# A change to a kernel

A Trainium2 kernel in raw Bass. Each change is traced through the code before it is run; then its result is given, and at the end why.

## The inputs

From the reference program:

~~~python
D_MODEL = 1024
BATCH = 1
SEQ = 512
DEPTH = 2
GRID_W = 64
CTX_LEN = 256
N_MIXERS = 4
GROUP_W = D_MODEL // N_MIXERS
MIX_W = N_MIXERS * GROUP_W
HEAD_DIM = 64
N_FOURIER = GROUP_W // HEAD_DIM
N_DIFF = GROUP_W // HEAD_DIM
DIFF_QK = HEAD_DIM // 2
DIFF_V = HEAD_DIM
N_NA = GROUP_W // HEAD_DIM
NA_KH_MAX = 8
NA_KW = 16
N_GMLP = GROUP_W // HEAD_DIM
CHUNK = 128
D_FF = 2816
CONV_W = 3
ROPE_BASE = 10000.0
Q_BLOCK = 128
EPS = 1e-6
IN_W = GROUP_W + 3 * GROUP_W + 3 * GROUP_W + 2 * GROUP_W
A_HEADS = 8
A_KV_HEADS = 2
A_HEAD_DIM = 64
A_WIDTH = A_HEADS * A_HEAD_DIM
IDX_HEADS = 8
IDX_DIM = 32
TOPK_MAX = 256
ROPE_THETA = 500000.0
ROPE_FRACTION = 4
SC_WIDTH = 512
SC_CONV = 3
RW_HEADS = 8
RW_HEAD_DIM = 64
RW_WIDTH = RW_HEADS * RW_HEAD_DIM
RW_W_LORA = 64
RW_A_LORA = 64
RW_G_LORA = 128
RW_IN = 3 * RW_WIDTH + RW_W_LORA + RW_A_LORA + RW_G_LORA
RW_GN_EPS = 64e-5
N_BRANCH = 3
BRANCH_WIDTH = 512
FFN_CONV = 3
RMS_EPS = 1e-6
POS_OFFSET_MAX = 4096
N_IN = sum(IN_SIZES)
def setup_inputs(seed=0):
    out = dict(first_inputs(seed))
    for name, value in second_inputs(seed + 1).items():
        if name != "x":
            out[name + "_2"] = value
    return out
def setup_inputs(seed=0):
    import zlib
    import numpy as np
    out = dict(_drawn_inputs(seed))
    spreads = {}
    factors = {'g_mix': 4.42,
     'g_ffn': 3.213,
     'diff_qn': 8.0,
     'diff_kn': 8.0,
     'diff_subln': 19.977,
     'na_qn': 8.0,
     'na_kn': 8.0,
     'na_rpb': 44.782,
     'gmlp_norm': 7.207,
     'gmlp_b': 7.324,
     'ffn_conv_b': 3.436,
     'b_gate_2': 7.65,
     'rw_k_k_2': 197.639,
     'rw_ln_w_2': 40.448,
     'rw_ln_b_2': 36.51,
     'norm_ffn_2': 13.396,
     'norm_final_2': 23.195,
     'norm_mix_2': 2.927,
     'rw_r_k_2': 3.626}
    for name, (base, spread) in spreads.items():
        noise = np.random.default_rng([zlib.crc32(name.encode()), seed]).standard_normal(out[name].shape)
        drawn = base * np.exp(spread * noise) if base else spread * noise
        out[name] = jnp.asarray(drawn.astype(out[name].dtype))
    for name, factor in factors.items():
        out[name] = (out[name] * factor).astype(out[name].dtype)
    return out
~~~

## The kernel

This version passes the check below. Parts that the changes do not touch are left out, as marked.

~~~python
from contextlib import ExitStack
import math
import numpy as np
import concourse.bass as bass
from concourse import mybir
F32 = mybir.dt.float32
F32R = mybir.dt.float32r
I32 = mybir.dt.int32
ALU = mybir.AluOpType
ACT = mybir.ActivationFunctionType
AX = mybir.AxisListType.X
MUL, ADD, SUB, MAXO, MINO = ALU.mult, ALU.add, ALU.subtract, ALU.max, ALU.min
P = 128
TL, TC = 512, 256
NEG = -1.0e30
# ... lines 16 to 31 left out
def chunk_masks():
# ... lines 33 to 39 left out
    return {k: v.astype(np.float32) for k, v in out.items()}
def constant_columns():
    cd, sd = dft(64, 0.125)
    parts = {"ident": np.eye(P, dtype=np.float32), "b32": block_ones(32, 1 / 32), "b64": block_ones(64, 1 / 64),
             "ones": np.full((P, P), 1 / 1024, np.float32), "bd64": block_ones(64, 1.0),
             "rot1": rope_swap(32, 16), "rotA": rope_swap(64, 8), "rotI": rope_swap(32, 4)}
    for name, d in (("cd", cd), ("sd", -sd)):
        m = np.zeros((P, P), np.float32)
        m[:64, :64] = d
        m[64:, 64:] = d
        parts[name] = m
    parts.update(chunk_masks())
    t = np.arange(P)
    parts["tri"] = np.where(t[None, :] <= t[:, None], 0.0, NEG).astype(np.float32)
# ... lines 54 to 56 left out
    parts["win"] = np.tile(np.where(win, 0.0, NEG).astype(np.float32), (2, 1))
    freqs = (10000.0 ** (-np.arange(8, dtype=np.float32) / 8)).astype(np.float32)
    n = np.arange(TL)
    ang = np.concatenate([(n // 64).astype(np.float32)[:, None] * freqs, (n % 64).astype(np.float32)[:, None] * freqs], 1)
    parts["cos1"] = np.tile(np.cos(ang).T.astype(np.float32), (8, 1))
    parts["sin1"] = np.tile(np.sin(ang).T.astype(np.float32), (8, 1))
    for name, period, half in (("invA", 64, 8), ("invI", 32, 4)):
        inv = (np.float32(500000.0) ** (-np.arange(half, dtype=np.float32) * np.float32(2.0) / np.float32(2 * half)))
        col = np.zeros((P, 1), np.float32)
        for i in range(P):
            if i % period < 2 * half:
                col[i, 0] = inv[i % period % half]
# ... lines 69 to 74 stand in the diff
    reset[:, ::64] = 0.0
    parts["reset"] = reset
    at, cols = {}, 0
    for k, v in parts.items():
        at[k] = (cols, v.shape[1])
        cols += v.shape[1]
    return np.concatenate(list(parts.values()), 1), at
# ... lines 82 to 91 left out
for _name, _n in (("b_ada", 96), ("g_mix", 16), ("g_ffn", 16), ("diff_qn", 2), ("diff_kn", 2), ("diff_subln", 2),
# ... lines 93 to 102 left out
    def up(self, *point):
        self.count += 1
        assert self.value.setdefault(point, self.count) == self.count, point
        return self.sem, 1
    def at(self, *point):
        return self.sem, self.value[point] if Counting.over else self.value.get(point, 0)
# ... lines 109 to 115 left out
    def wait_ge(self, *pairs):
        for sem, value in pairs:
            if self.seen.get(sem.name, 0) < value:
                self.seen[sem.name] = value
                self.e.wait_ge(sem, value)
def program(nc, d):
    ctx = ExitStack()
    with ctx:
# ... lines 124 to 126 left out
        def signal(name):
            signals[name] = Signal(sem(name))
            return signals[name]
        def sb(name, shape, dt=F32):
            return ctx.enter_context(nc.sbuf_tensor(name, shape, dt))
        def overlay(*specs):
            with ExitStack() as c:
                return [c.enter_context(nc.sbuf_tensor(name, shape, dt)) for name, shape, dt in specs]
        cst = sb("cst", [P, CONST.shape[1]])
        vec = sb("vec", [P, NVEC])
        ring = sb("ring", [P, 3, 2048])
        XL, XC = sb("XL", [P, 8, TL]), sb("XC", [P, 8, TC])
        small = sb("small", [P, 1240])
        AR = 24300
        HL, ar, HC, ringb = overlay(("HL", [P, 8, TL], F32), ("ar", [P, AR], F32), ("HC", [P, 8, TC], F32),
                                    ("ringb", [P, 2, 2048], F32))
        _, WH, WL = overlay(("hole_w", [P, 4096 + AR], F32), ("WH", [P, 3, 1024], F32R), ("WL", [P, 3, 1024], F32R))
        FH, FL, AH, AL, ftmp = overlay(("FH", [P, 6144], F32R), ("FL", [P, 6144], F32R), ("AH", [P, 5376], F32R),
                                       ("AL", [P, 5376], F32R), ("ftmp", [P, 4608], F32))
        _, GH, GL, BH, BL, gtmp = overlay(("hole_g", [P, 14336], F32), ("GH", [P, 8, TL], F32R), ("GL", [P, 8, TL], F32R),
# ... lines 147 to 153 left out
        def C(name):
            a, n = CONST_AT[name]
            return cst[:, a:a + n]
        def vc(name, i, n=1):
            a, m = VEC[name]
            assert i + n <= m
            return vec[:, a + i:a + i + n]
        def bank(i):
            return ps[:, i, :]
# ... lines 163 to 170 stand in the diff
            return (small[:, o:o + 96].rearrange("p (j s) -> p j s", s=2), small[:, o + 96:o + 112].rearrange("p (j s) -> p j s", s=2),
                    small[:, o + 112:o + 128].rearrange("p (j s) -> p j s", s=2))
        in_const, in_vec, in_x, in_ctx, in_cond, in_lam, in_rpb, in_pos, out_sem = (
            sem(n) for n in ("in_const", "in_vec", "in_x", "in_ctx", "in_cond", "in_lam", "in_rpb", "in_pos", "out"))
        ring_in = [sem(f"ring{i}") for i in range(5)]
        ring_at, ring_state = {}, {}
        def landed(key):
            return (ring_in[ring_at[key][0]], ring_at[key][1]) if key in ring_at else (ring_in[0], 0)
        def ring_buf(key, n):
            i = ring_at[key][0] if key in ring_at else 0
            return ring[:, i, 0:n] if i < 3 else ringb[:, i - 3, 0:n]
        def load(e, w, key, src, n, until, slots=(0, 1, 2, 3, 4)):
            while ring_state["turn"] % 5 not in slots:
                ring_state["turn"] += 1
            i = ring_state["turn"] % 5
            ring_state["turn"] += 1
            ring_state[i, "n"] += 16
            ring_at[key] = (i, ring_state[i, "n"])
            w.wait_ge(*(s.at(*p) for s, p in ring_state[i, "until"]))
            ring_state[i, "until"] = until
            dst = ring_buf(key, n)
            if len(src.shape) == 3:
                dst = dst.rearrange("p (o f) -> p o f", o=src.shape[1])
            e.dma_start(dst, src).then_inc(ring_in[i], 16)
        sum_mm, mod_mm, lin_mm, stat_mm, rot_mm, qk_mm, turn_mm, pv_mm, loc_mm, sub_mm, fed = (
# ... lines 196 to 209 stand in the diff
                for g in list(flight):
                    if next(g, None) is None:
                        flight.remove(g)
                if u is not None and next(u, None) is not None:
# ... lines 214 to 223 left out
        def scalar_squares(e, w, tag, k, segs, buf, nbuf, *ready):
            for i, (x, _, n, _) in enumerate(segs):
                if square_by_act(k, i):
# ... lines 227 to 230 left out
                    e.activation(buf(s)[:, 0:n], x[:, k, :], ACT.Square).then_inc(*sq_a.up(tag, k, i))
        def gpsimd_squares(e, w, tag, k, segs, buf, nbuf, *ready):
            for i, (x, _, n, _) in enumerate(segs):
                if not square_by_act(k, i):
# ... lines 235 to 238 left out
                    e.tensor_tensor(buf(s)[:, 0:n], x[:, k, :], x[:, k, :], MUL).then_inc(*sq_g.up(tag, k, i))
        def tensor_squares(e, w, tag, k, segs, buf, *ready):
            for i, (x, _, n, _) in enumerate(segs):
                w.wait_ge((sq_a if square_by_act(k, i) else sq_g).at(tag, k, i), *ready)
                e.matmul(bank(6 + i)[:, 0:n], C("ones"), buf(k * len(segs) + i)[:, 0:n], start=k == 0,
                         stop=k == 7).then_inc(*sum_mm.up(tag, k, i))
        def scalar_inverse_root(e, w, tag, segs, r, *ready):
            for i, (_, _, n, _) in enumerate(segs):
                w.wait_ge(sum_mm.at(tag, 7, len(segs) - 1), *ready)
                e.activation(r(i)[:, 0:n], bank(6 + i)[:, 0:n], ACT.Ln, bias=C("e6")).then_inc(*norm_a.up("ln", tag, i))
                w.wait_ge(norm_a.at("ln", tag, i))
                e.activation(r(i)[:, 0:n], r(i)[:, 0:n], ACT.Exp, scale=-0.5).then_inc(*norm_a.up("inv", tag, i))
        def sync_start(e, w):
            e.dma_start(cst[:, :], d["const"]).then_inc(in_const, 16)
            e.dma_start(vec[:, :], d["vecs"]).then_inc(in_vec, 16)
            e.dma_start(XL[:, :, :], d["xT"]).then_inc(in_x, 16)
            e.dma_start(XC[:, :, :], d["ctxT"]).then_inc(in_ctx, 16)
            e.dma_start(small[:, 0:16], d["cond"]).then_inc(in_cond, 16)
# ... lines 257 to 302 stand in the diff
            return [(in_x, 16), (in_ctx, 16), (in_const, 16)] if l == 0 else [res_v.at(0, "ffn", 7, 0)]
        def vector_mix_norm(e, w, l):
            lv = lamv[:, 128 * l:128 * l + 128].rearrange("p (a b c) -> p a b c", a=2, b=2)
# ... lines 306 to 310 left out
            for k in range(8):
                w.wait_ge(norm_a.at("inv", (l, "mix"), 0))
                if k >= 3:
                    w.wait_ge(h_a.at(l, k - 3, 0))
# ... lines 315 to 320 left out
            e.tensor_scalar(tiny[:, 86:87], vc("diff_subln", l), 1.0 - lam_init, None, MUL).then_inc(*lam_v.up(l, "subl"))
        def lam_exp(l):
            return norm_a.at("lam", l)
        def gpsimd_mix_norm(e, w, l):
            for k in range(8):
                w.wait_ge(norm_a.at("inv", (l, "mix"), 1))
                if k >= 2:
                    w.wait_ge(h_a.at(l, k - 2, 1))
                u = ar[:, 23808 + 256 * (k % 1):24064] if k % 2 == 0 else tmp1(2)[:, 512:768]
                e.tensor_tensor(u, XC[:, k, :], tmp1(1)[:, 0:256], MUL).then_inc(*u_g.up((l, "mix"), k, 1))
        def scalar_mix_norm(e, w, l):
            MOD, GM, _ = mods(l)
            scalar_inverse_root(e, w, (l, "mix"), mix_segs(l), tmp1, *mix_x_ready(l))
            w.wait_ge(lam_v.at(l, "dot"))
            e.activation(tiny[:, 82:84], tiny[:, 80:82], ACT.Exp).then_inc(*norm_a.up("lam", l))
            w.wait_ge(mod_v.at(l, "g_mix"))
            for k in range(8):
                for i, (_, h, n, s) in enumerate(mix_segs(l)):
                    w.wait_ge((u_g if i else u_v).at((l, "mix"), k, i))
                    u = tmp1(2 + k % 3)[:, 0:512] if i == 0 else ar[:, 23808:24064] if k % 2 == 0 else tmp1(2)[:, 512:768]
                    e.activation(h[:, k, :], u, ACT.Identity, scale=GM[:, k, s:s + 1],
                                 bias=MOD[:, k, s:s + 1]).then_inc(*h_a.up(l, k, i))
# ... lines 343 to 378 left out
        def tensor_project(e, w, l):
# ... lines 380 to 387 left out
            def unit(p, kind, gi, j, parts):
                wt = ring_buf(("in", l, kind), 2048)
                w.wait_ge(landed(("in", l, kind)))
                if kind in COL:
                    for a in parts:
                        pr = slot_for(p, a)
                        for b in range(2):
                            t = a + b
                            h = HL[:, :, t * 128:t * 128 + 128] if t < 4 else HC[:, :, (t - 4) * 128:(t - 3) * 128]
                            for k in range(8):
                                w.wait_ge(h_a.at(l, k, 0), h_a.at(l, k, 1))
# ... lines 399 to 404 left out
                for k in range(8):
                    w.wait_ge(h_a.at(l, k, 0), h_a.at(l, k, 1))
# ... lines 407 to 416 left out
                w.wait_ge(head_a.at("sq", l, p))
                if p:
                    w.wait_ge(head_a.at("ln", l, max(q for q in range(p) if proj_units(l)[q][0] not in (*COL, "u"))))
# ... lines 420 to 423 left out
                if kind[0] == "d":
                    yield 1
                    yield 1
                    w.wait_ge(head_v.at(l, p), norm_a.at("inv", (l, "mix"), 1))
                    if p:
                        w.wait_ge(rot_v.at(l, p - 1, "sin"))
                    e.matmul(bank(6), C("rot1"), PF[:, BASE[kind] + j, 0:512], start=True, stop=True).then_inc(*rot_mm.up(l, p))
            pipeline([unit(p, *u) for p, u in enumerate(proj_units(l))])
        def vector_project(e, w, l):
            def unit(p, kind, gi, j, parts):
# ... lines 434 to 443 left out
                w.wait_ge(head_a.at("inv", l, p), lin_v.at(l, p))
                e.scalar_tensor_tensor(out=x, in0=x, scalar=gain, in1=tmp1(2 + p % 3)[:, 0:n], op0=MUL,
                                       op1=MUL).then_inc(*head_v.up(l, p))
                if kind[0] == "d":
# ... lines 448 to 451 left out
                    e.tensor_tensor(u, bank(6), C("sin1"), MUL).then_inc(*rot_v.up(l, p, "sin"))
                    w.wait_ge(rot_v.at(l, p, "sin"), rot_g.at(l, p))
                    e.tensor_tensor(PF[:, c, 0:512], PF[:, c, 0:512], u, ADD).then_inc(*rot_v.up(l, p, "out"))
            pipeline([unit(p, *u) for p, u in enumerate(proj_units(l))])
        def scalar_project(e, w, l):
            turns = proj_turns(l)
            def unit(p, kind, gi, j, parts):
                if kind in COL:
                    for a in parts:
                        w.wait_ge(lin_mm.at(l, p, a))
                        e.activation(PT[:, a:a + 2, COL[kind]:COL[kind] + 256],
                                     two(turns.index((p, a)) % 2).rearrange("p (b c) -> p b c", b=2)[:, :, 0:256],
                                     ACT.Gelu_apprx_tanh if kind == "gv" else ACT.Copy).then_inc(*lin_a.up(l, p, a))
# ... lines 465 to 467 left out
                if kind == "u":
                    w.wait_ge(lin_mm.at(l, p, 0))
                    e.activation(PF[:, c, 0:n], two(turns.index((p, 0)) % 2)[:, 0:n], ACT.Gelu_apprx_tanh).then_inc(*lin_a.up(l, p, 0))
# ... lines 471 to 473 left out
                e.activation(sq, PF[:, c, 0:n], ACT.Square).then_inc(*head_a.up("sq", l, p))
# ... lines 475 to 477 left out
                e.activation(sq, two(2)[:, 0:n], ACT.Ln, bias=C("e6")).then_inc(*head_a.up("ln", l, p))
                w.wait_ge(head_a.at("ln", l, p))
                e.activation(sq, sq, ACT.Exp, scale=-0.5).then_inc(*head_a.up("inv", l, p))
            pipeline([unit(p, *u) for p, u in enumerate(proj_units(l))])
        def gpsimd_project(e, w, l):
            def unit(p, kind, gi, j, parts):
# ... lines 484 to 491 left out
                e.tensor_tensor(x, x, C("cos1"), MUL).then_inc(*rot_g.up(l, p))
# ... lines 493 to 502 left out
        def scores_taken(l, u, c):
            jt, hh, qi, kind, sort = att_units(l)[u]
            if sort == "na" and kind == "lat":
                return [soft_v.at(l, u, "bias"), soft_a.at(l, u, "ctx")]
            return [soft_a.at(l, u, "exp", c)]
        def beside_items(l):
            tts = list(range(6 if l == 0 else 4))
            out = [("stat", tts[i:i + 2]) for i in range(0, len(tts), 2)]
# ... lines 511 to 520 stand in the diff
            for x, it in enumerate(beside_items(l)):
                do(x, it)
                for _ in range(1 if l == 0 else 3):
                    yield 1
        def sync_attend(e, w, l):
            last = len(att_units(l)) - 1
            w.wait_ge(h_read(l))
            e.dma_start(TB, d["rpb"][l]).then_inc(in_rpb, 16)
            load(e, w, ("ws", l), d["gmlp_wsT"][l], 512, [(loc_mm, (l, "gm", 1, (4, 6) if l == 0 else (0, 4)))])
            load(e, w, ("fc", l, 0), d["four_l"][0], 2048, [(loc_mm, (l, "fc", 0, 1))])
            load(e, w, ("fs", l, 0), d["four_l"][1], 2048, [(loc_mm, (l, "fs", 0, 1))])
# ... lines 532 to 538 stand in the diff
            units, turns = att_units(l), soft_turns(l)
            items = beside_items(l)
            def unit(u, jt, hh, qi, kind, sort):
                qc = qi * 128 + (512 if kind == "ctx" else 0)
# ... lines 543 to 547 left out
                for c in range(2 if sort == "diff" else 1):
                    t = turns.index((u, c))
                    w.wait_ge(qm_g.at(l, u // 4, sort), pf_ready(l, ki, jt))
# ... lines 551 to 561 left out
                w.wait_ge(soft_v.at(l, u, "w") if sort == "diff" else soft_a.at(l, u, "w"))
                if u:
                    w.wait_ge(wt_v.at(l, u - 1), *([wt_a.at(l, u - 1)] if att_units(l)[u - 1][3] == "lat" else []))
                else:
                    w.wait_ge(head_a.at("ln", l, unit_of(l, "nk", 1)))
                for b in range(nb):
                    mm = e.transpose(two(2)[:, b * 128:b * 128 + 128], e_[:, b * 128:b * 128 + 128], C("ident"))
# ... lines 569 to 572 left out
                w.wait_ge(wt_v.at(l, u), *([wt_a.at(l, u)] if kind == "lat" else []))
                w.wait_ge(pv_a.at(l, u - 1) if u else rot_v.at(l, unit_of(l, "dk", 1), "sin"))
                for x, b in enumerate(vb):
                    w.wait_ge(pt_ready(l, vk, b))
                    mm = e.matmul(bank(6)[p0:p0 + 64, 0:128], PT[:, b, col + h * 64:col + h * 64 + 64],
                                  tmp1(3)[:, x * 128:x * 128 + 128], start=x == 0, stop=x == nb - 1)
                mm.then_inc(*pv_mm.up(l, u))
            def item(x, it):
                if it[0] == "stat":
                    return
# ... lines 583 to 590 stand in the diff
                    wt = ring_buf(("ws", l), 512)
                    w.wait_ge(landed(("ws", l)))
                    for g in (2 * f, 2 * f + 1):
                        for t in range(a, b):
                            w.wait_ge(loc_v.at(l, "v", t))
                            r0 = g % 2 * 64
                            mm = e.matmul(pr[r0:r0 + 64, (t - a) * 128:(t - a) * 128 + 128], PT[:, t, 768 + g * 64:768 + g * 64 + 64],
                                          wt[:, g * 128:g * 128 + 128], start=True, stop=True)
                else:
                    op, part, f = it
                    tts, n, _ = four(l, part)
                    if op == "fp":
                        w.wait_ge(loc_a.at(l, "fc", part, f), loc_v.at(l, "fs", part, f, "out"))
                        e.matmul(pr[:, 0:n], C("cd"), LB[:, 0:n], start=True, stop=False)
                        mm = e.matmul(pr[:, 0:n], C("sd"), LB[:, 512:512 + n], start=False, stop=True)
                    else:
                        key, off = ((op, l, 0), 0) if part == 0 else (("fc", l, 1), 0 if op == "fc" else 512)
                        wt = ring_buf(key, 2048 if part == 0 else 1024)
                        w.wait_ge(landed(key))
                        for x, t in enumerate(tts):
                            w.wait_ge(pt_ready(l, "f", t))
                            mm = e.matmul(pr[:, 0:n], PT[:, t, f * 128:f * 128 + 128], wt[:, off + x * n:off + x * n + n],
# ... lines 613 to 616 left out
            for j in (2, 3):
                w.wait_ge(sub_a.at(l, j, "sq"))
                w.wait_ge(*(scores_taken(l, *turns[j - 4])))
                mm = e.matmul(two(j - 2)[:, 0:512], C("b64"), tmp1(j)[:, 0:512], start=True, stop=True)
                if n > 512:
                    mm = e.matmul(two(j - 2)[:, 512:n], C("b64"), tmp1(j)[:, 512:n], start=True, stop=True)
                mm.then_inc(*sub_mm.up(l, j))
        def vector_attend(e, w, l):
# ... lines 625 to 628 left out
            e.tensor_tensor(TB2, TB2, C("win").rearrange("p (o x) -> p o x", o=1).to_broadcast([P, 60, 64]), ADD).then_inc(*tb_v.up(l))
# ... lines 630 to 632 left out
            def peak(u, c, src, scale):
                s = stat(u, c)
                e.tensor_reduce(s[:, 0:1], src, AX, MAXO).then_inc(*soft_v.up(l, u, "max", c))
                w.wait_ge(soft_v.at(l, u, "max", c))
                e.tensor_scalar(s[:, 1:2], s[:, 0:1], -scale, None, MUL).then_inc(*soft_v.up(l, u, "peak", c))
            def inverse(u, c):
                s = stat(u, c)
                w.wait_ge(soft_a.at(l, u, "exp", c))
                e.reciprocal(s[:, 3:4], s[:, 2:3]).then_inc(*soft_v.up(l, u, "inv", c))
            def unit(u, jt, hh, qi, kind, sort):
# ... lines 643 to 657 left out
                else:
                    pr = two(turns.index((u, 0)) % 2)
                    w.wait_ge(qk_mm.at(l, u, 0))
                    if kind == "lat":
# ... lines 662 to 665 left out
                        w.wait_ge(soft_v.at(l, u, "bias"), soft_a.at(l, u, "ctx"))
# ... lines 667 to 678 left out
            def item(x, it):
                if it[0] == "stat":
                    for t in it[1]:
                        w.wait_ge(loc_g.at(l, t))
                        e.tensor_reduce(rs[:, t, :], LB[:, 256 * (t % 4):256 * (t % 4) + 256].rearrange("p (g c) -> p g c", g=4), AX,
                                        ADD).then_inc(*loc_v.up(l, "sum", t))
                        w.wait_ge(loc_v.at(l, "sum", t))
                        e.tensor_scalar(rs[:, t, :], rs[:, t, :], 1 / 64, None, MUL).then_inc(*loc_v.up(l, "mean", t))
                    for t in it[1]:
                        v3 = PT[:, t, 768:1024].rearrange("p (g c) -> p g c", g=4)
                        w.wait_ge(loc_a.at(l, "inv", t))
# ... lines 690 to 699 stand in the diff
                    _, f, (a, b) = it
                    k, n = b - a, (b - a) * 128
                    u = LB[:, 0:n]
                    bs = bsr[:, (2 * l + f) * 128:(2 * l + f) * 128 + 128].rearrange("p (o x) -> p o x", o=1).to_broadcast([P, k, 128])
                    w.wait_ge((in_lam, 32))
                    e.scalar_tensor_tensor(out=u.rearrange("p (a x) -> p a x", a=k), in0=bank(7)[:, 0:n].rearrange("p (a x) -> p a x", a=k),
                                           scalar=vc("gmlp_norm", 2 * l + f), in1=bs, op0=MUL, op1=ADD).then_inc(*loc_v.up(l, *it, "out"))
# ... lines 707 to 709 left out
                op, part, f = it
                _, n, c0 = four(l, part)
                if op == "fs":
                    e.tensor_copy(LB[:, 512:512 + n], bank(7)[:, 0:n]).then_inc(*loc_v.up(l, *it, "out"))
                else:
                    e.tensor_copy(Y[:, f, c0:c0 + n], bank(7)[:, 0:n]).then_inc(*loc_v.up(l, *it, "out"))
            pipeline([unit(u, *x) for u, x in enumerate(units)], beside(l, item))
            n = 768 if l == 0 else 512
            for j in (2, 3):
                w.wait_ge(sub_a.at(l, j, "inv"), lam_v.at(l, "subl"))
                e.scalar_tensor_tensor(out=Y[:, j, 0:n], in0=Y[:, j, 0:n], scalar=tiny[:, 86:87], in1=tmp1(j)[:, 0:n], op0=MUL,
                                       op1=MUL).then_inc(*sub_v.up(l, j))
        def scalar_attend(e, w, l):
# ... lines 723 to 726 left out
            def unit(u, jt, hh, qi, kind, sort):
# ... lines 728 to 730 left out
                if sort == "diff":
                    for c in range(2):
                        s = stat(u, c)
                        w.wait_ge(soft_v.at(l, u, "peak", c))
                        e.activation((e0, e1)[c][:, 0:n], two(turns.index((u, c)) % 2)[:, 0:n], ACT.Exp, bias=s[:, 1:2], scale=32 ** -0.5,
                                     accum_out=s[:, 2:3]).then_inc(*soft_a.up(l, u, "exp", c))
                else:
                    s, pr = stat(u, 0), two(turns.index((u, 0)) % 2)
                    if kind == "lat":
                        w.wait_ge(qk_mm.at(l, u, 0))
                        e.activation(e0[:, 512:n], pr[:, 512:n], ACT.Copy, scale=0.125).then_inc(*soft_a.up(l, u, "ctx"))
                        w.wait_ge(soft_v.at(l, u, "peak", 0), soft_a.at(l, u, "ctx"))
                        e.activation(e0[:, 0:n], e0[:, 0:n], ACT.Exp, bias=s[:, 1:2], accum_out=s[:, 2:3]).then_inc(*soft_a.up(l, u, "exp", 0))
                    else:
                        w.wait_ge(soft_v.at(l, u, "peak", 0))
                        e.activation(e0[:, 0:n], pr[:, 0:n], ACT.Exp, bias=s[:, 1:2], scale=0.125,
                                     accum_out=s[:, 2:3]).then_inc(*soft_a.up(l, u, "exp", 0))
                    w.wait_ge(soft_v.at(l, u, "inv", 0), soft_a.at(l, u, "exp", 0))
                    e.activation(e0[:, 0:n], e0[:, 0:n], ACT.Copy, scale=s[:, 3:4]).then_inc(*soft_a.up(l, u, "w"))
                yield 1
                yield 1
                if kind == "lat":
# ... lines 753 to 755 left out
                    e.activation(tmp1(3)[:, 512:n], two(2)[:, 512:n], ACT.Copy).then_inc(*wt_a.up(l, u))
# ... lines 757 to 759 left out
                e.activation(Y[p0:p0 + 64, j, qc:qc + 128], bank(6)[p0:p0 + 64, 0:128], ACT.Copy).then_inc(*pv_a.up(l, u))
            def item(x, it):
                if it[0] == "stat":
                    for t in it[1]:
                        w.wait_ge(loc_v.at(l, "mean", t))
# ... lines 765 to 770 stand in the diff
                    e.activation(LB[:, 0:n], bank(7)[:, 0:n], ACT.Copy).then_inc(*loc_a.up(l, *it))
            pipeline([unit(u, *x) for u, x in enumerate(units)], beside(l, item))
            n = 768 if l == 0 else 512
            for j in (2, 3):
                w.wait_ge(pv_a.at(l, len(units) - 1))
                e.activation(tmp1(j)[:, 0:n], Y[:, j, 0:n], ACT.Square).then_inc(*sub_a.up(l, j, "sq"))
            for j in (2, 3):
                w.wait_ge(sub_mm.at(l, j))
                e.activation(tmp1(j)[:, 0:n], two(j - 2)[:, 0:n], ACT.Ln, bias=C("e6")).then_inc(*sub_a.up(l, j, "ln"))
                w.wait_ge(sub_a.at(l, j, "ln"))
                e.activation(tmp1(j)[:, 0:n], tmp1(j)[:, 0:n], ACT.Exp, scale=-0.5).then_inc(*sub_a.up(l, j, "inv"))
        def gpsimd_attend(e, w, l):
            units = att_units(l)
            def unit(u, jt, hh, qi, kind, sort):
                if u % 4 == 0:
# ... lines 786 to 790 left out
                    for s, a, b, c, kq in (("diff", 0, 4, 0, "dq"), ("na", 4, 6, 4, "nq")):
                        w.wait_ge(pf_ready(l, kq, jt))
                        e.tensor_tensor(qm[:, a:b, :], PF[:, c + jt, qc:qc + 128].rearrange("p (o x) -> p o x", o=1).to_broadcast([P, b - a, 128]),
                                        C("mask4" if s == "diff" else "mask2").rearrange("p (a o) -> p a o", o=1).to_broadcast([P, b - a, 128]),
                                        MUL).then_inc(*qm_g.up(l, u // 4, s))
                return
                yield 1
            def item(x, it):
                if it[0] == "stat":
                    for t in it[1]:
                        if t >= 4:
                            w.wait_ge(loc_v.at(l, "sum", t - 4))
                        v = PT[:, t, 768:1024]
                        w.wait_ge(pt_ready(l, "gv", t), pf_ready(l, "nk", 1))
                        e.tensor_tensor(LB[:, 256 * (t % 4):256 * (t % 4) + 256], v, v, MUL).then_inc(*loc_g.up(l, t))
# ... lines 806 to 841 left out
        def sync_feed(e, w, L):
# ... lines 843 to 845 left out
            for j, (src, n, views, _) in enumerate(JOBS[L]):
# ... lines 847 to 850 left out
                if L in (1, 2) and j == first_up(L) // 2 + 6:
                    w.wait_ge(fed.at(L, first_up(L) + 1))
                    e.dma_start(fbuf(L, 6).bitcast(I32), d["pos"].to_broadcast([P, 512])).then_inc(in_pos, 16)
# ... lines 854 to 862 left out
        def scalar_feed(e, w, L, n, *ready):
            if n < len(VIEWS[L]):
                view, wh, _ = weights_of(L, n)
                w.wait_ge(landed(("fed", L, VIEWS[L][n][0])), *ready)
# ... lines 867 to 870 left out
                e.activation(wh, view, ACT.Copy).then_inc(*whi_a.up(L, n))
        def vector_feed(e, w, L, n):
            if n < len(VIEWS[L]) and low_by_vector(n):
                view, wh, wl = weights_of(L, n)
                w.wait_ge(landed(("fed", L, VIEWS[L][n][0])), whi_a.at(L, n))
                e.tensor_tensor(wl, view, wh.bitcast(F32), SUB).then_inc(*wlo_v.up(L, n))
        def gpsimd_feed(e, w, L, n):
            if n < len(VIEWS[L]) and not low_by_vector(n):
                view, wh, wl = weights_of(L, n)
                w.wait_ge(landed(("fed", L, VIEWS[L][n][0])), whi_a.at(L, n))
                e.tensor_tensor(wl, view, wh.bitcast(F32), SUB).then_inc(*wlo_g.up(L, n))
        def tensor_fed(e, w, L, n, out, pieces, ready, order=None):
            _, wh, wl = weights_of(L, n)
            K = VIEWS[L][n][2]
            w.wait_ge(whi_a.at(L, n), low_ready(L, n))
# ... lines 886 to 911 left out
        def tensor_out(e, w, l):
            last, turns = len(att_units(l)) - 1, soft_turns(l)
            segs = segs_of(l)
            for jj in range(8):
                if jj >= 3:
                    w.wait_ge(res_v.at(l, "out", jj - 3, len(segs) - 1))
                else:
                    w.wait_ge(sub_a.at(l, 3, "ln"), wt_v.at(l, last), *([wt_a.at(l, last)] if l else []))
# ... lines 920 to 924 left out
        def scalar_out(e, w, l):
# ... lines 926 to 928 left out
            for k in Y_ORDER:
                if not y_high_by_vector(k):
                    w.wait_ge(*y_made(l, k))
                    e.activation(YH[:, k, 0:n], Y[:, k, 0:n], ACT.Copy).then_inc(*split_a.up(l, "yh", k))
# ... lines 933 to 935 left out
        def vector_out(e, w, l):
            n = 768 if l == 0 else 512
            MOD = mods(l)[0]
# ... lines 939 to 978 left out
        def vector_ffn_norm(e, w, L):
# ... lines 980 to 990 left out
            def parts(k):
# ... lines 992 to 1004 left out
        def scalar_ffn_norm(e, w, L):
            FHn, FLn = f_tiles(L)
            scalar_inverse_root(e, w, (L, "ffn"), segs_of(L), lambda i: f_root(L, i))
            if L < 2:
                MOD, _, GF = mods(L)
# ... lines 1010 to 1018 left out
        def gpsimd_ffn_norm(e, w, L):
# ... lines 1020 to 1026 left out
            def parts(k):
# ... lines 1028 to 1084 left out
        def tensor_ffn(e, w, L):
            FHn, FLn = f_tiles(L)
            turns, ch = ffn_turns(L), chunks_of(width(L))
            def free(what, x, y):
# ... lines 1089 to 1095 left out
                        tensor_fed(e, w, L, n + j, ffn_psum(L, "up", x, j),
                                   lambda k: [(FHn[:, k, c:c + m], FLn[:, k, c:c + m], c) for c, m in cols_of(L)], lambda k: f_split(L, k))
# ... lines 1098 to 1271 left out
        def tensor_lin(e, w, L, key, off, step, out):
            w.wait_ge(landed(key))
            wt = ring_buf(key, 2048 if step == 256 else 1024)
# ... lines 1275 to 1278 left out
        def tensor_turned(e, w, L):
# ... lines 1280 to 1288 left out
            def values():
                wt, pr = ring_buf(("wvw", L), 8 * 136), two(2)
# ... lines 1291 to 1567 left out
        at, bt, kt, rt = (cells(512 * i) for i in range(11, 15))
# ... lines 1569 to 1885 left out
                e.scalar_tensor_tensor(out=at, in0=KN, scalar=-1.0, in1=TLP, op0=MUL, op1=MUL).then_inc(*rw_v.up(L, pp, "at"))
# ... lines 1887 to 1932 left out
                e.tensor_tensor(rt, rt, back_slot("P")[:, 0:512], ADD).then_inc(*rw_v.up(L, pp, "P"))
# ... lines 1934 to 2096 left out
        def gpsimd_mix(e, w, L):
# ... lines 2098 to 2104 left out
            for x in range(12):
# ... lines 2106 to 2114 left out
                for j in range(2):
                    c = 2 * i + j
                    m = MIX[:, c, :]
                    if g:
                        w.wait_ge(gate_v.at(L, "up", x, j), gate_v.at(L, "up", i, j) if g == 1 else gate_g.at(L, "add", x - 4, j))
                        e.tensor_tensor(m, m, gate_buf(2 * x + j), ADD).then_inc(*gate_g.up(L, "add", x, j))
                    if g == 2:
                        w.wait_ge(gate_a.at(L, "mh", c), *all_split(L))
                        e.tensor_tensor(ML[:, c, :], m, MH[:, c, :].bitcast(F32), SUB).then_inc(*gate_g.up(L, "ml", c))
# ... lines 2124 to 2237 left out
def arrange(x):
# ... lines 2239 to 2275 left out
    out["wada"] = both(lambda l: tiles(f["w_ada"][l], 256))
# ... lines 2277 to 2301 left out
    return {k: np.ascontiguousarray(v) for k, v in out.items()}
def kernel(**inputs):
    import numpy as _np
# ... lines 2305 to 2311 stand in the diff
    program(nc, d)
    r = _run(nc, [{"in_" + n: a for n, a in arrays.items()}], core_ids=[0])
    o = r.results[0]["out_0"]
    return _np.ascontiguousarray(o.transpose(2, 1, 0)).reshape(1, TL, 1024)
~~~

## The check

Each version is built for the chip and then run in the instruction-level simulator with its race detector on. The run must end, and the outputs must be finite and agree with the reference within bounds. A version can fail by a data race, a semaphore race, a deadlock, NaN or inf, wrong values, a read of memory that it has not written, or a refusal by the build. The simulator fills memory that was never written with NaN and refuses most reads of bytes that still belong to an earlier tile.

## Change 1, to the kernel above

~~~diff
--- before.py
+++ after.py
@@ -69,6 +69,10 @@
         parts[name] = col
     parts["mask4"] = block_ones(32, 1.0)[:, ::32]
     parts["mask2"] = block_ones(64, 1.0)[:, ::64]
+    sel = np.zeros((P, 2), np.float32)
+    for i in range(2):
+        sel[i::32, i] = 1.0
+    parts["sel"] = sel
     parts["e6"] = np.full((P, 1), 1e-6, np.float32)
     parts["e64"] = np.full((P, 1), 64e-5, np.float32)
     reset = np.ones((P, TL), np.float32)
@@ -163,8 +167,8 @@
         def two(s):
             return ps[:, 2 * s:2 * s + 2, :].rearrange("p b c -> p (b c)")
         cosA, sinA, cosI, sinI = (xcf[:, 512 * i:512 * i + 512] for i in range(4))
-        silc = small[:, 1040:1056]
-        silc3 = silc.rearrange("p (k s) -> p k s", s=2)
+        silp = sb("silp", [P, 8, 32])
+        modp = sb("modp", [P, 2, 512])
         lamv, bsr, tiny = small[:, 16:272], small[:, 272:784], small[:, 1040:1240]
         def mods(li):
             o = 784 + 128 * li
@@ -196,14 +200,14 @@
             signal(n) for n in ("sum_mm", "mod_mm", "lin_mm", "stat_mm", "rot_mm", "qk_mm", "turn_mm", "pv_mm", "loc_mm",
                                 "sub_mm", "fed"))
         idx_mm, rw_mm = signal("idx_mm"), signal("rw_mm")
-        silu_a, sq_a, norm_a, h_a, lin_a, head_a, loc_a, soft_a, wt_a, pv_a, sub_a, whi_a, split_a, ffn_a, rope_a, idx_a, rw_a, gate_a = (
-            signal(n) for n in ("silu_a", "sq_a", "norm_a", "h_a", "lin_a", "head_a", "loc_a", "soft_a", "wt_a", "pv_a", "sub_a",
+        silu_a, mod_a, sq_a, norm_a, h_a, lin_a, head_a, loc_a, soft_a, wt_a, pv_a, sub_a, whi_a, split_a, ffn_a, rope_a, idx_a, rw_a, gate_a = (
+            signal(n) for n in ("silu_a", "mod_a", "sq_a", "norm_a", "h_a", "lin_a", "head_a", "loc_a", "soft_a", "wt_a", "pv_a", "sub_a",
                                 "whi_a", "split_a", "ffn_a", "rope_a", "idx_a", "rw_a", "gate_a"))
         mod_v, lam_v, u_v, lin_v, head_v, rot_v, tb_v, loc_v, soft_v, wt_v, sub_v, wlo_v, split_v, res_v, ffn_v, rope_v, idx_v, rw_v, gate_v = (
             signal(n) for n in ("mod_v", "lam_v", "u_v", "lin_v", "head_v", "rot_v", "tb_v", "loc_v", "soft_v", "wt_v", "sub_v",
                                 "wlo_v", "split_v", "res_v", "ffn_v", "rope_v", "idx_v", "rw_v", "gate_v"))
-        sq_g, u_g, rot_g, qm_g, loc_g, wlo_g, split_g, ffn_g, rw_g, gate_g = (
-            signal(n) for n in ("sq_g", "u_g", "rot_g", "qm_g", "loc_g", "wlo_g", "split_g", "ffn_g", "rw_g", "gate_g"))
+        silu_g, sq_g, u_g, rot_g, qm_g, loc_g, wlo_g, split_g, ffn_g, rw_g, gate_g = (
+            signal(n) for n in ("silu_g", "sq_g", "u_g", "rot_g", "qm_g", "loc_g", "wlo_g", "split_g", "ffn_g", "rw_g", "gate_g"))
         def pipeline(units, beside=None):
             flight = []
             for u in [*units] + [None] * 8:
@@ -257,46 +261,66 @@
             e.dma_start(lamv, d["lam"]).then_inc(in_lam, 16)
             e.dma_start(bsr, d["gmlp_bs"]).then_inc(in_lam, 16)
             for i in range(8):
-                load(e, w, ("ada", 0, i), d["wada"][0, i], 2048, [(mod_mm, (0, i))])
+                load(e, w, ("ada", 0, i), d["wada"][0, i], 2048, [(mod_mm, (0, i, "part"))])
         def tmp1(i):
             return ar[:, 19968 + 768 * i:19968 + 768 * (i + 1)]
         def sq_buf0(s):
             return tmp1(s % 5)
-        def tensor_mod(e, w, li, i, pr, *free):
-            w.wait_ge(landed(("ada", li, i)), silu_a.at(), (in_const, 16), *free)
-            wt = ring_buf(("ada", li, i), 2048)
-            for j in range(2):
-                for k in range(8):
-                    mm = e.matmul(pr[:, 2 * j:2 * j + 2], wt[:, k * 256 + j * 128:k * 256 + j * 128 + 128], silc3[:, k, :],
-                                  start=k == 0, stop=k == 7)
+        def tensor_mod_parts(e, w, li, i, pr, *free):
+            w.wait_ge(silu_a.at(), silu_g.at(), *free)
+            for b in range(2):
+                wt = ring_buf(("ada", li, i + b), 2048)
+                w.wait_ge(landed(("ada", li, i + b)))
+                for r in range(2):
+                    for q in range(4):
+                        k = 4 * r + q
+                        mm = e.matmul(pr[32 * q:32 * q + 32, 256 * b:256 * b + 256], silp[:, k, :], wt[:, k * 256:k * 256 + 256],
+                                      start=r == 0, stop=r == 1)
+                mm.then_inc(*mod_mm.up(li, i + b, "part"))
+        def scalar_mod(e, w, li, i, pr):
+            w.wait_ge(mod_mm.at(li, i, "part"), mod_mm.at(li, i + 1, "part"))
+            if (li, i) >= (0, 4):
+                w.wait_ge(mod_mm.at(li - (i < 4), i - 4 if i >= 4 else i + 20))
+            e.activation(modp[:, i // 2 % 2, :], pr, ACT.Copy).then_inc(*mod_a.up(li, i))
+        def tensor_mod_sum(e, w, li, i, pr, *free):
+            w.wait_ge(mod_a.at(li, i), (in_const, 16), *free)
+            for j in range(4):
+                mm = e.matmul(pr[:, 2 * j:2 * j + 2], modp[:, i // 2 % 2, 128 * j:128 * j + 128], C("sel"), start=True, stop=True)
             mm.then_inc(*mod_mm.up(li, i))
         def vector_mod(e, w, li, i, pr):
             MOD, GM, GF = mods(li)
             w.wait_ge(mod_mm.at(li, i), (in_vec, 16))
-            bb = vc("b_ada", 48 * li + 2 * i, 2).rearrange("p (j o) -> p j o", o=1).to_broadcast([P, 2, 2])
-            e.tensor_tensor(MOD[:, 2 * i:2 * i + 2, :], pr[:, 0:4].rearrange("p (j s) -> p j s", s=2), bb,
+            bb = vc("b_ada", 48 * li + 2 * i, 4).rearrange("p (j o) -> p j o", o=1).to_broadcast([P, 4, 2])
+            e.tensor_tensor(MOD[:, 2 * i:2 * i + 4, :], pr[:, 0:8].rearrange("p (j s) -> p j s", s=2), bb,
                             ADD).then_inc(*mod_v.up(li, i))
-            if i in (7, 23):
-                dst, src, g = (GM, MOD[:, 8:16, :], "g_mix") if i == 7 else (GF, MOD[:, 32:40, :], "g_ffn")
+            if i in (6, 22):
+                dst, src, g = (GM, MOD[:, 8:16, :], "g_mix") if i == 6 else (GF, MOD[:, 32:40, :], "g_ffn")
                 gb = vc(g, 8 * li, 8).rearrange("p (j o) -> p j o", o=1).to_broadcast([P, 8, 2])
                 w.wait_ge(mod_v.at(li, i))
                 e.scalar_tensor_tensor(out=dst, in0=src, scalar=1.0, in1=gb, op0=ADD, op1=MUL).then_inc(*mod_v.up(li, g))
         def tensor_start(e, w):
             for k in range(8):
                 tensor_squares(e, w, (0, "mix"), k, segs_of(0), sq_buf0, (in_const, 16))
-            for i in range(8):
-                tensor_mod(e, w, 0, i, bank(i % 4), *([mod_v.at(0, i - 4)] if i >= 4 else []))
+            for m in range(5):
+                if m < 4:
+                    tensor_mod_parts(e, w, 0, 2 * m, bank(m % 2), *([mod_a.at(0, 2 * m - 4)] if m >= 2 else []))
+                if m:
+                    tensor_mod_sum(e, w, 0, 2 * m - 2, bank(2 + m % 2), *([mod_v.at(0, 2 * m - 6)] if m >= 3 else []))
         def scalar_start(e, w):
             w.wait_ge((in_cond, 16))
-            e.activation(silc, small[:, 0:16], ACT.Silu).then_inc(*silu_a.up())
+            w.wait_ge(silu_g.at())
+            e.activation(silp[:, :, 0:2], small[:, 0:16].rearrange("p (k s) -> p k s", s=2), ACT.Silu).then_inc(*silu_a.up())
             for k in range(8):
                 scalar_squares(e, w, (0, "mix"), k, segs_of(0), sq_buf0, 5, (in_x, 16), (in_ctx, 16))
+            for m in range(4):
+                scalar_mod(e, w, 0, 2 * m, bank(m % 2))
         def gpsimd_start(e, w):
+            e.memset(silp[:, :, :], 0.0).then_inc(*silu_g.up())
             for k in range(8):
                 gpsimd_squares(e, w, (0, "mix"), k, segs_of(0), sq_buf0, 5, (in_x, 16), (in_ctx, 16))
         def vector_start(e, w):
-            for i in range(8):
-                vector_mod(e, w, 0, i, bank(i % 4))
+            for m in range(4):
+                vector_mod(e, w, 0, 2 * m, bank(2 + (m + 1) % 2))
         def mix_segs(l):
             return [(XL, HL, 512, 0), (XC, HC, 256, 1)]
         def mix_x_ready(l):
@@ -511,10 +535,12 @@
             out += [("gm", f, c) for f in range(2) for c in ([(0, 4), (4, 6)] if l == 0 else [(0, 4)])]
             out += [(x, p, f) for p in range(2 if l == 0 else 1) for f in range(2) for x in ("fc", "fs", "fp")]
             if l == 0:
-                out += [("mod", 0, i) for i in range(8, 24)] + [("mod", 1, i) for i in range(24)]
+                out += [(x, li, i) for li, a in ((0, 8), (1, 0)) for i in range(a, 24, 2) for x in ("parts", "sum")]
             return out
         def beside_taken(l, it):
-            if it[0] == "mod":
+            if it[0] == "parts":
+                return mod_a.at(it[1], it[2])
+            if it[0] == "sum":
                 return mod_v.at(it[1], it[2])
             return loc_a.at(l, *it) if it[0] == "fc" else loc_v.at(l, *it, "out")
         def beside(l, do):
@@ -532,7 +558,7 @@
             if l == 0:
                 load(e, w, ("fc", l, 1), d["four_c"], 1024, [(loc_mm, (l, "fs", 1, 1))])
                 for li, i in [(0, i) for i in range(8, 24)] + [(1, i) for i in range(24)]:
-                    load(e, w, ("ada", li, i), d["wada"][li, i], 2048, [(mod_mm, (li, i))])
+                    load(e, w, ("ada", li, i), d["wada"][li, i], 2048, [(mod_mm, (li, i, "part"))])
         def four(l, part):
             return ([0, 1, 2, 3], 512, 0) if part == 0 else ([4, 5], 256, 512)
         def tensor_attend(e, w, l):
@@ -583,8 +609,11 @@
                 before = [i for i in items[:x] if i[0] != "stat"]
                 w.wait_ge(beside_taken(l, before[-1]) if before else norm_a.at("inv", (l, "mix"), len(segs_of(0)) - 1))
                 pr = bank(7)
-                if it[0] == "mod":
-                    tensor_mod(e, w, it[1], it[2], pr)
+                if it[0] == "parts":
+                    tensor_mod_parts(e, w, it[1], it[2], pr)
+                    return
+                if it[0] == "sum":
+                    tensor_mod_sum(e, w, it[1], it[2], pr)
                     return
                 if it[0] == "gm":
                     _, f, (a, b) = it
@@ -690,10 +719,9 @@
                         e.tensor_tensor(v3, v3, rs[:, t, :].rearrange("p (g o) -> p g o", o=1).to_broadcast([P, 4, 64]),
                                         MUL).then_inc(*loc_v.up(l, "v", t))
                     return
-                if it[0] == "mod":
+                if it[0] == "sum":
                     vector_mod(e, w, it[1], it[2], bank(7))
-                    return
-                if it[0] == "fc":
+                if it[0] in ("parts", "sum", "fc"):
                     return
                 w.wait_ge(loc_mm.at(l, *it))
                 if it[0] == "gm":
@@ -765,6 +793,8 @@
                         e.activation(rs[:, t, :], rs[:, t, :], ACT.Ln, bias=C("e6")).then_inc(*loc_a.up(l, "ln", t))
                         w.wait_ge(loc_a.at(l, "ln", t))
                         e.activation(rs[:, t, :], rs[:, t, :], ACT.Exp, scale=-0.5).then_inc(*loc_a.up(l, "inv", t))
+                elif it[0] == "parts":
+                    scalar_mod(e, w, it[1], it[2], bank(7))
                 elif it[0] == "fc":
                     n = four(l, it[1])[1]
                     w.wait_ge(loc_mm.at(l, *it))
@@ -2305,7 +2335,7 @@
     import concourse.bacc as _bacc
     from concourse import mybir as _mybir
     from concourse.bass_utils import run_bass_kernel_spmd as _run
-    nc = _bacc.Bacc("TRN2", target_bir_lowering=False, num_devices=1)
+    nc = _bacc.Bacc("TRN2", target_bir_lowering=False, num_devices=1, dynamic_dma_scratch_size=1024)
     arrays = arrange(inputs)
     d = {n: nc.dram_tensor("in_" + n, a.shape, _mybir.dt.from_np(a.dtype), kind="ExternalInput").ap() for n, a in arrays.items()}
     d["out"] = nc.dram_tensor("out_0", (P, 8, TL), F32, kind="ExternalOutput").ap()
~~~

### Trace

1. The hunks in order.
- Constants: `sel` [128, 2], one at rows i, i+32, i+64, i+96 of column i; `cst` grows by 8 bytes per partition.
- Tiles: `silc` in `small` goes; `silp = sb("silp", [P, 8, 32])` (1024 bytes) and `modp = sb("modp", [P, 2, 512])` (4096 bytes) come.
- Signals: `mod_a`, `silu_g`.
- Start: ring release on `(0, i, "part")`; `tensor_mod_parts`, `scalar_mod`, `tensor_mod_sum`, four-block `vector_mod`; PSUM banks 0 to 3; a memset of `silp`.
- Attend: `("parts", ...)` and `("sum", ...)` items on bank 7, their taken rules, and ring release on parts.
- Build: `dynamic_dma_scratch_size=1024`.

2. Arithmetic of the parts. For b=0, r=0, q=0..3, lhsT is `silp[:, q, :]` (K=128, M=32), rhs is 256 columns, and the output is partitions 32q to 32q+31, columns 0 to 255. r=1 adds k=4+q. Does the b=1 `start` damage b=0? The Trainium skill's PSUM page says that a first matmul clears bits, not data, over the bank and the written quadrants. Both b=0 additions are already issued, and matmuls complete in order. Columns 0 to 255 keep their sums. All 128 rows and 512 columns are written before the copy.

3. Arithmetic of the sum. `modp[:, slot, 128j:128j+128]` is lhsT and `sel` is rhs, giving channel by s, the sum over rows s+32q. Columns 128j for j=0..3 are blocks 2i+j, matching `MOD[:, 2 * i:2 * i + 4, :]` and four biases. At i=6 this is blocks 12 to 15, and the earlier i=4 gave 8 to 11, so GM reads complete data after `w.wait_ge(mod_v.at(li, i))`. At i=22 the blocks are 44 to 47; GF reads 32 to 39 from i=16 and i=18. The values are right if `silp` is right.

4. Operands. Column tiles start at 0, 32, 64 and 96, which the Trainium skill's TensorE page permits. They share a bank but use the same full row tile. The output width is at most 512 fp32. GpSimd memsets SBUF only, and ACT reads PSUM and writes fp32 to SBUF. This is legal.

5. Start banks. m=0: parts 0 in bank 0. m=1: parts 2 in bank 1, sum 0 in bank 3. m=2: parts 4 in bank 0 after `mod_a.at(0, 0)`, sum 2 in bank 2. m=3: sum 4 in bank 3 after `mod_v.at(0, 0)`. m=4: sum 6 in bank 2 after `mod_v.at(0, 2)`. Vector m=0 reads bank 3, m=1 bank 2, the same parity. No bank is reused early.

6. Is there a cycle through the ring or `modp`? Loads 0 to 4 fill five slots; load 5 waits for part (0,0), which needs only loads 0 and, for the pair, 1. Load 6 waits for part (0,1). ACT at i=4 waits `mod_mm.at(0, 0)`, which PE issued at m=1. At (1,0) it waits (0,20), at (1,2) it waits (0,22), at (0,8) it waits (0,4). Each comes earlier on PE, so the chain advances.

7. Bank 7 in attend. Parts wait for the previous item's taker; sum waits for `mod_a` of the parts; the following parts wait for `mod_v`. Vector handles sum and then returns; ACT handles parts. The item count is 8·2 + 12·2 = 40, equal to the old 16+24.

8. First writes of `silp`. GpSimd zeroes it, ACT waits `silu_g.at()` and writes columns 0 and 1, and PE waits both. No NaN enters during the start.

9. Where do `silp` and `modp` lie? `sb` enters the outer context. `overlay` uses `with ExitStack() as c: return [...]`, so each group's tensors are deallocated on return, and the next group starts at the same base. That is how `hole_w` with 4096+24300 elements skips exactly HL and `ar`, putting WH over HC. After the last printed overlay the space from HL's first byte upward is free again. `silp` and `modp` are created after those overlays, below `two`, so on the printed lines they take bytes 0 to 1023 and 1024 to 5119 of the HL region. Lines 147 to 153 are left out; a tensor reserving the region there would change this.

10. Could that still be harmless at start? HL is first written by `e.activation(h[:, k, :], ...)` with k=0, after `mod_v.at(l, "g_mix")`, which follows the i=6 sum. All start reads of `silp` and `modp` precede it in a semaphore chain. Thus there is no race there, and GM for layer 0's mix is right.

11. Then HL[:, 0, :] covers 2048 bytes, all of `silp` and the first 1024 bytes of `modp`. Nothing rewrites `silp`: the memset and Silu run only at start. In layer 0 attend, `tensor_mod_parts(e, w, 0, 8, ...)` through (1,22) use `silp[:, k, :]` as weights. Columns 0 and 1 of each k now no longer hold silu(cond). `sel` passes precisely those rows, so MOD blocks 16 to 47 of layer 0 and all of layer 1 get finite but false values. The old `silc` sat in `small`, outside this region.

12. Does a race come sooner? In attend, ACT writes `modp` over HL[:, 0..2, :]. The projections on PE read HL; the parts follow them on the same engine, and `scalar_mod` waits for the parts, so those reads are ordered. The region's other tenants then are in unprinted lines.

13. Space. `ring` 24576, XL and XC 24576, `small` 4960 and the HL group 138160 make 192272 bytes; `cst` and `vec` cannot be formed in full. The smaller scratch frees up to 15 KiB, against at most 5128 new bytes. Printed DMAs are issued from `sync`, whose descriptors the Trainium skill says use no SBUF ring. No refusal follows.

14. Weighing. PSUM rotation, ring and waits close. The leading fault is `silp` sharing HL's bytes: on every schedule later modulations no longer read silu(cond). The doubt is whether an omitted line holds that region; the reduced scratch hints that the new tiles may have needed real room. Wrong values are the forecast.

Verdict before the run: it gives wrong values (chance of passing: 46 in 100).

### Result

The version read memory that it had not written, or went out of bounds.

~~~text
RuntimeError: Attempt to read data for sbuf tensor silp (id: 36) accessed memory that's potentially conflicting with
  - HL (line 138, 
~~~

## Trying a fix

Steps 9 and 11 found this fault. The message names `silp` as read and `HL` as the tensor in conflict, and its line 138 belongs to `HL`. The repair must reserve `silp` and `modp` before the first `overlay`, beside `small`, so that every overlay group starts above both.

~~~diff
--- before.py
+++ after.py
@@ -142,4 +142,6 @@
         XL, XC = sb("XL", [P, 8, TL]), sb("XC", [P, 8, TC])
         small = sb("small", [P, 1240])
+        silp = sb("silp", [P, 8, 32])
+        modp = sb("modp", [P, 2, 512])
         AR = 24300
         HL, ar, HC, ringb = overlay(("HL", [P, 8, TL], F32), ("ar", [P, AR], F32), ("HC", [P, 8, TC], F32),
@@ -168,6 +170,4 @@
             return ps[:, 2 * s:2 * s + 2, :].rearrange("p b c -> p (b c)")
         cosA, sinA, cosI, sinI = (xcf[:, 512 * i:512 * i + 512] for i in range(4))
-        silp = sb("silp", [P, 8, 32])
-        modp = sb("modp", [P, 2, 512])
         lamv, bsr, tiny = small[:, 16:272], small[:, 272:784], small[:, 1040:1240]
         def mods(li):
~~~

Both tiles now stay allocated below every overlay group, and all groups shift together, so `hole_w` still skips exactly `HL` and `ar`. The risk is space: each group's top rises by 5120 bytes, plus 8 for `sel`, while the smaller scratch should free 15360. The PSUM rotation, the `modp` slots and the ring waits were recounted and close. A later fault in left-out lines could still have been hidden, but none is indicated. Chance of passing: 88 in 100.

The patched version passed the check.

The run confirms that reserving both tiles beside `small` clears the refusal and that the shifted layout builds; the patched version was not run on a chip. It cures the fault, adds no wait and gives up no part of the change. The try's "must reserve" before the first `overlay` is too strong: a wider `small`, with `silp` and `modp` as slices of it, would serve as well.

## Why change 1 failed

The rule comes from the check: most reads of bytes that hold another tile's data are refused. A tensor from `sb` that is written once and read for long, as `silp` is, keeps its data only while no overlay group writes its bytes, and a semaphore chain cannot restore what was overwritten. The message is cut off and does not show which read was refused; that it was one in attend follows from the order in step 10. Before the change `silc` was a slice of `small`, which was reserved before the first `overlay`.

By the code a chip would be harmed too: the weights would be normalized activations, or whatever a tenant in unprinted lines had since written there, instead of silu(cond), and `sel` would pass the result into `MOD` (not run).

The trace in hindsight. Steps 9 to 11 found the shared bytes and the stale reads, but the forecast of how the version would fail was wrong. Step 11 said the blocks "get finite but false values" and step 14 carried that to wrong values. It was assumed that the numbers would reach the output comparison. The check as printed "refuses most reads of bytes that still belong to an earlier tile", and that refusal precedes any comparison. Step 8 asked only about NaN during the start, not whose data the later reads meet.

Step 14 also weighed the smaller scratch as a sign that the tiles needed real room. The setting `dynamic_dma_scratch_size=1024` makes room but reserves nothing for `silp`, so it said nothing about the address. The patched version keeps the bank 7, ring and `modp` rotation of steps 5 to 7, and it passed.

To carry over. When a change adds a long-lived raw Bass tensor to a kernel that overlays by releasing and reallocating, check that no overlay group is laid over its bytes while its data is still needed; creating it before the first overlay is one way. Otherwise most reads of bytes that an overlaid tensor has written, and that the new tensor has not written again, are refused by the simulator before any value is compared.
